# A change to a kernel

A Trainium2 kernel in raw Bass. Each change is traced through the code before it is run; then its result is given, and at the end why.

## The inputs

From the reference program:

~~~python
D_MODEL = 1024
BATCH = 1
SEQ = 256
DEPTH = 2
DEC_BATCH = 8
DEC_SEQ = 1
PAST_LEN = 2048
PAGE_SIZE = 128
POOL_WIDTH = D_MODEL // 2
POOL_WINDOWS = (2, 4, 8, 16)
N_POOL_GROUPS = len(POOL_WINDOWS)
POOL_GROUP = POOL_WIDTH // N_POOL_GROUPS
POOL_STATE = max(POOL_WINDOWS) - 1
SSM_WIDTH = D_MODEL // 2
SSM_GROUP = 16
N_SSM_GROUPS = SSM_WIDTH // SSM_GROUP
SSM_STATE = 64
DT_MIN = 1e-3
DT_MAX = 1e-1
IN_WIDTH = POOL_WIDTH + SSM_WIDTH + 2 * D_MODEL
D_FF = 11 * D_MODEL // 4
N_EXPERTS = 8
TOP_K = 2
D_FF_EXPERT = 7 * D_MODEL // 2
N_DENSE = (DEPTH + 1) // 2
N_MOE = DEPTH // 2
ALPHA = (2.0 * DEPTH) ** 0.25
BETA = (8.0 * DEPTH) ** -0.25
LN_EPS = 1e-5
kernel_name = "hybrid_pool_s5_deepnorm_moe_step"
~~~

The reference program's inputs, by name, type and shape:

~~~text
x_prompt: float32 [1, 256, 1024]
x_sample: float32 [8, 1, 1024]
state_pool: float32 [2, 8, 15, 512]
state_ssm_re: float32 [2, 8, 32, 64]
state_ssm_im: float32 [2, 8, 32, 64]
ln1_g: float32 [2, 1024]
ln1_b: float32 [2, 1024]
w_in: float32 [2, 1024, 3072]
b_in: float32 [2, 3072]
w_pool: float32 [2, 4, 128, 128]
pool_scale: float32 [2, 512]
lambda_re: float32 [2, 32, 64]
lambda_im: float32 [2, 32, 64]
log_dt: float32 [2, 32]
b_re: float32 [2, 32, 64, 16]
b_im: float32 [2, 32, 64, 16]
c_re: float32 [2, 32, 16, 64]
c_im: float32 [2, 32, 16, 64]
d_skip: float32 [2, 32, 16]
w_glu: float32 [2, 512, 512]
b_glu: float32 [2, 512]
w_proj_a: float32 [2, 512, 1024]
w_proj_b: float32 [2, 512, 1024]
w_out: float32 [2, 1024, 1024]
ln2_g: float32 [2, 1024]
ln2_b: float32 [2, 1024]
w_ffn_gate: float32 [1, 1024, 2816]
w_ffn_up: float32 [1, 1024, 2816]
w_ffn_down: float32 [1, 2816, 1024]
w_router: float32 [1, 1024, 8]
b_router: float32 [1, 8]
w_moe_gate: float32 [1, 8, 1024, 3584]
w_moe_up: float32 [1, 8, 1024, 3584]
w_moe_down: float32 [1, 8, 3584, 1024]
~~~

## The kernel

This version passes the check below. Parts that the changes do not touch are left out, as marked.

~~~python
import math
from contextlib import ExitStack
import concourse.bass as bass
from concourse import mybir
F32 = mybir.dt.float32
F32R = mybir.dt.float32r
I32 = mybir.dt.int32
ALU = mybir.AluOpType
ACT = mybir.ActivationFunctionType
AX = mybir.AxisListType
P = 128
D = 1024
KD = D // P
SEQ = 256
NDEC = 8
T = SEQ + NDEC
TILES = ((0, P), (P, P), (2 * P, NDEC))
DEPTH = 2
CHUNK = 8
NCH = SEQ // CHUNK
UC = NCH + NDEC
# ... lines 22 to 26 left out
NG = 32
# ... lines 28 to 32 left out
NFT = FF // P
NE = 8
FE = 7 * D // 2
FCH = 512
NFC = FE // FCH
ALPHA = (2.0 * DEPTH) ** 0.25
# ... lines 39 to 45 left out
NBANK = 8
MAXPASS = 3 * NE
# ... lines 48 to 54 left out
        for key, at in [(("ub", l), PW), (("ua", l), 0)] + [(("gate", l, n), PW + SW + 512 * n) for n in range(4)]:
# ... lines 56 to 75 left out
for _f in range(NFC + 1):
# ... lines 77 to 81 left out
def psum_plan():
    tiles = [(("x", k), "ad"[k % 2]) for k in range(KD)]
# ... lines 84 to 86 left out
    for l in range(DEPTH):
# ... lines 88 to 98 left out
        tiles += [(("pa", l, m), "d") for m in range(KD)]
        tiles += [(("y", l, i), "ad"[i % 2]) for i in range(NG // 4)]
        tiles += [(("yt", l, k), "a") for k in range(4)] + [(("ytd", l), "a"), (("state", l), "a"), (("stated", l), "a")]
        tiles += [(("glu", l, m), "a") for m in range(4)]
        tiles += [(("pb", l, m), "d") for m in range(KD)] + [(("out", l, m), "d") for m in range(KD)]
        tiles += [(("mean", l, 0), "d"), (("var", l, 0), "d")]
        if l == 0:
            for f in range(NFT):
                tiles += [(("fg", f), "a"), (("fu", f), "d")]
                if f == 3:
                    tiles += [(("ct", 1, r), "d") for r in range(2)]
# ... lines 110 to 116 stand in the diff
        self.keys = [k for k, _ in tiles]
        self.filled = {k: i + 1 for i, (k, _) in enumerate(tiles)}
        count = {"a": 0, "d": 0}
        self.emptied = {}
        for k, owner in tiles:
            count[owner] += 1
# ... lines 123 to 143 stand in the diff
            return ctx.enter_context(nc.sbuf_tensor(name, shape, dt))
        def sem(name):
            return ctx.enter_context(nc.semaphore(name))
# ... lines 147 to 153 stand in the diff
        colD = sb("colD", [P, 8])
        dskT = sb("dskT", [GC, DEPTH * NG])
        tiny = sb("tiny", [P, 20, DEPTH * NQ])
        powv = sb("powv", [P, 2, NQ, CHUNK])
        scr = sb("scr", [P, 2, NQ * NCH // 2])
        ident = sb("ident", [P, P])
        tri = sb("tri", [P, P])
        ones = sb("ones", [P, P])
        avg = sb("avg", [P, P])
        iota = sb("iota", [P, P])
        pmask = sb("pmask", [NDEC * PSTATE, 4, NDEC])
# ... lines 165 to 173 left out
        npass_i = sb("npass_i", [1, 1], I32)
# ... lines 175 to 177 left out
        with ExitStack() as early:
            def sb_early(name, shape):
                return early.enter_context(nc.sbuf_tensor(name, shape, F32))
# ... lines 181 to 195 left out
        xg_hi = sb("xg_hi", [P, KD, P], F32R)
        xg_lo = sb("xg_lo", [P, KD, P], F32R)
# ... lines 198 to 203 left out
        hT = wide_t[:, 0:NFT, :]
# ... lines 205 to 219 left out
        def block3(a, x, y, z=None):
            if z is None:
                return part(a, "p (x y) -> p x y", x=x, of=(x, y))
            return part(a, "p (x y z) -> p x y z", x=x, y=y, of=(x, y, z))
        toep = block3(0, NG, P)
        w1T = [block3(4096 + 2048 * r, NQ, P) for r in range(2)]
        vmat = [block3(8192 + 2304 * r, NQ, NPOW, GC) for r in range(2)]
        w1n = [block3(WORK + 2048 * r, NQ, CHUNK, GC) for r in range(2)]
        kern = block3(WORK, NG, P)
        utok = block3(WORK, NG, CHUNK, GC)
        ytok = block3(WORK, CHUNK, NG, GC)
        ucol = block3(WORK + 4096, NG, UC)
        sprev = [block3(WORK + 4096 + NG * UC + NQ * UC * r, NQ, UC) for r in range(2)]
        turned = [r_all[:, 4 * T + 512 * r:4 * T + 512 * r + 512].rearrange("p (q c) -> p q c", q=NQ) for r in range(2)]
        mixed = [wide[:, 20 * T + 512 * r:20 * T + 512 * r + 512].rearrange("p (q c) -> p q c", q=NQ) for r in range(2)]
# ... lines 235 to 258 stand in the diff
        dsk = r_all[0:DEPTH * NG, 3 * P:3 * P + GC]
        iota_i = r_all[:, 4 * P:5 * P].bitcast(I32)
        rows = [spool[0:PSTATE, :], rows_d[:, :]]
        bank = [ctx.enter_context(nc.psum_tensor(f"bank{i}", [P, 512], F32)) for i in range(NBANK)]
        landed = [sem(f"weights_landed{i}") for i in range(RING)]
        used = sem("weights_used")
        filled = sem("tiles_filled")
        emptied = {"a": sem("tiles_emptied_by_act"), "d": sem("tiles_emptied_by_dve")}
        x_in, prm_in, cols_in, layer_in, router_in, lnb_in, stored = map(
            sem, ("x_in", "params_in", "columns_in", "layer_in", "router_in", "lnb_in", "stored"))
        pool_step, dve_step = sem("gpsimd_step"), sem("dve_step")
        const_ready, prm_rows, prm_ready = sem("constants_ready"), sem("prm_rows_ready"), sem("params_transposed")
        exp_arg, exp_ready, trig_arg, trig_ready = map(sem, ("exp_arg", "exp_ready", "trig_arg", "trig_ready"))
        vmat_ready, w1n_ready = sem("vmat_ready"), sem("w1n_ready")
        kern_ready, toep_zero, toep_ready, utok_zero = map(sem, ("kern_ready", "toep_zero", "toep_ready", "utok_zero"))
        udec_ready = sem("udec_ready")
        gelu_arg, gelu_tanh, y_ready, ob_ready, m_ready = map(
            sem, ("gelu_arg", "gelu_tanh", "y_ready", "ob_ready", "merged_ready"))
        centred, squared, std_ready, norm_ready, x_next = map(
            sem, ("centred", "squared", "std_ready", "norm_ready", "x_next"))
        rows_out, states_out = sem("rows_out"), sem("states_out")
        sel_ready, rexp_arg, rexp_ready, npass_ready = map(
# ... lines 281 to 287 stand in the diff
            return bank[tiles.bank[key]]
        def wait_emptied(eng, key):
# ... lines 290 to 296 stand in the diff
            eng.wait_ge(emptied[owner],
                        i * per_pass.count[owner] + (tiles.count[owner] + n - back * per_pass.count[owner]))
        def landed_slot(eng, s, i):
            at = n_plan + s
            eng.wait_ge(landed[at % RING], i * (16 * PER_PASS // RING) + 16 * (at // RING + 1))
# ... lines 302 to 304 left out
        def load_columns(eng, which, signal):
            for at, name, n in which:
                src = w[name].rearrange("l n -> (l n)").rearrange("(r n) -> r n", n=P)[0:n, :]
                eng.dma_start(cols[at:at + n, :], src).then_inc(signal, 16)
        LAYER_DMAS = 10
        def all_passes(eng):
            eng.wait_ge(npass_ready, 1)
            return eng.Fori(0, eng.value_load(npass_i[0:1, 0:1], min_val=NE, max_val=MAXPASS))
        block = ctx.enter_context(nc.Block())
        @block.sync
        def _(sp):
# ... lines 316 to 345 left out
            sp.wait_ge(npass_ready, 1)
            npass = sp.value_load(npass_i[0:1, 0:1], min_val=NE, max_val=MAXPASS)
# ... lines 348 to 352 left out
        def _(pool):
            n_step = 0
            def step(ins):
                nonlocal n_step
                n_step += 1
                ins.then_inc(pool_step, 1)
                pool.wait_ge(pool_step, n_step)
            def ready(ins):
# ... lines 361 to 373 left out
            pool.memset(utok[NCH:UC, :, :, :], 0.0).then_inc(utok_zero, 1)
# ... lines 375 to 395 left out
            for l in range(DEPTH):
                pool.dma_start(pool_s[l, :, 0:PSTATE - 1, :].rearrange("b r n -> b (r n)"),
                               w["state_pool"][l, :, 1:PSTATE, :].rearrange("b r n -> b (r n)")).then_inc(stored, 16)
                if l == 1:
                    toeplitz(l)
                    pool.wait_ge(toep_ready, 16 * CHUNK * 2)
                    pool.memset(utok[NCH:UC, :, :, :], 0.0).then_inc(utok_zero, 1)
# ... lines 403 to 408 left out
                for r, (one, dec) in enumerate(((re_p, re_s), (im_p, im_s))):
                    pool.dma_start(one[l].rearrange("a g p -> (a g p)").rearrange("(q n) -> q n", n=P),
                                   srow_p[:, r, :]).then_inc(states_out, 16)
                    pool.dma_start(dec[l].rearrange("b g p -> (b g p)").rearrange("(q n) -> q n", n=P),
# ... lines 413 to 418 stand in the diff
                pool.wait_ge(y_out, h + 1)
                if m == P:
                    for jl in range(4):
                        pool.dma_start(y_prompt[0].rearrange("(c j) n -> j c n", j=CHUNK)[4 * h + jl],
                                       acc[32 * jl:32 * jl + 32, h, :]).then_inc(stored, 16)
                        n_stored += 1
                else:
                    pool.dma_start(y_sample.rearrange("b o n -> (b o) n"), acc[0:m, h, :]).then_inc(stored, 16)
# ... lines 427 to 431 left out
        def _(act):
# ... lines 433 to 450 left out
            for k in range(0, KD, 2):
                act.activation(xT[:, k, :], tile_in(act, ("x", k))[:, 0:T], ACT.Copy).then_inc(emptied["a"], 1)
# ... lines 453 to 459 left out
            act.activation(tiny[:, 7, :], tiny[:, 5, :], ACT.Sin, bias=consts[:, 1:2], scale=-1.0).then_inc(trig_ready, 1)
            def transposed_w1(l):
                for r in range(2):
                    for i in range(4):
                        act.activation(w1T[r][:, 4 * i:4 * i + 4, :],
                                       tile_in(act, ("w1t", l, r, i))[:, :].rearrange("p (q n) -> p q n", q=4),
                                       ACT.Copy).then_inc(emptied["a"], 1)
            def mixer(l):
                act.wait_ge(prm_ready, 3)
                for m in range(4):
                    ps = tile_in(act, ("ua", l, m))
                    bias = colT[:, C_BIN + 24 * l + m:C_BIN + 24 * l + m + 1]
                    act.activation(udec[:, m, :], ps[:, SEQ:T], ACT.Identity, bias=bias).then_inc(udec_ready, 1)
# ... lines 473 to 475 left out
                for i in range(3):
                    a, b = 12 * i, min(12 * i + 12, NG)
                    act.activation(ucol[:, a:b, :],
                                   tile_in(act, ("ut", l, i))[:, 0:(b - a) * UC].rearrange("p (g c) -> p g c", c=UC),
                                   ACT.Copy).then_inc(emptied["a"], 1)
# ... lines 481 to 483 left out
                for r in range(2):
                    act.activation(sprev[r][:, :, NCH:UC],
                                   tile_in(act, ("h0", l, r))[:, 0:P].rearrange("p (b q) -> p q b", q=NQ),
                                   ACT.Copy).then_inc(emptied["a"], 1)
                for s in range(2):
                    n = (PSTATE, NDEC)[s]
                    act.activation(rows[s], tile_in(act, ("rows", l, s))[0:n, :], ACT.Copy).then_inc(emptied["a"], 1)
                if l == 0:
                    transposed_w1(l)
                for g in range(4):
                    act.activation(oaT[:, g, :], tile_in(act, ("mix", l, g))[:, 0:T], ACT.Copy,
                                   scale=colD[:, 4 * l + g:4 * l + g + 1]).then_inc(emptied["a"], 1)
                for i in range(0, NG // 4, 2):
                    to = ytok.rearrange("p j (q h) c -> p h j q c", h=2)[0:UC, 0, :, 2 * i:2 * i + 4, :]
                    act.activation(to,
                                   tile_in(act, ("y", l, i))[0:UC, :].rearrange("p (g j c) -> p j g c", g=4, j=CHUNK),
                                   ACT.Copy).then_inc(emptied["a"], 1)
                for k in range(4):
                    ps = tile_in(act, ("yt", l, k))
                    act.activation(yT[:, k, 0:SEQ], ps[:, 0:SEQ], ACT.Copy, scale=0.5)
                    act.activation(gel[:, k, 0:SEQ], ps[:, 0:SEQ], ACT.Square, scale=math.sqrt(0.044715)).then_inc(emptied["a"], 1)
                ps = tile_in(act, ("ytd", l))[:, 0:4 * NDEC].rearrange("p (k b) -> p k b", k=4)
                act.activation(yT[:, :, SEQ:T], ps, ACT.Copy, scale=0.5)
                act.activation(gel[:, :, SEQ:T], ps, ACT.Square, scale=math.sqrt(0.044715)).then_inc(emptied["a"], 1)
                if l == 1:
                    act.wait_ge(states_out, 16 * 4)
                act.activation(srow_p[:, :, :], tile_in(act, ("state", l))[0:NQ, 0:2 * P]
                               .rearrange("p (r n) -> p r n", r=2), ACT.Copy).then_inc(emptied["a"], 1)
                act.activation(srow[:, :, :], tile_in(act, ("stated", l))[:, 0:2 * P]
                               .rearrange("p (r n) -> p r n", r=2), ACT.Copy).then_inc(emptied["a"], 1)
# ... lines 514 to 536 left out
            def dense_ffn():
                act.wait_ge(rows_out, 16 * 2)
                load_layer(1)
                for f in range(NFT):
                    if f >= 2:
                        wait_emptied(act, ("fu", f - 2))
                    act.activation(silu_f[:, f % 2, :], tile_in(act, ("fg", f))[:, 0:T], ACT.Silu)\
                        .then_inc(emptied["a"], 1)
                transposed_w1(1)
            mixer(0)
            layer_norm(0, 0)
            dense_ffn()
# ... lines 549 to 570 stand in the diff
                    act.wait_ge(used, i * PER_PASS + (n_plan + s - PAIRS + 1))
                    act.activation(w_hi[s % PAIRS][:, :], ring_slot[:, :], ACT.Copy).then_inc(w_hi_ready, 1)
                def hidden_hi(f):
                    g = (f - 2) % NFC
                    act.wait_ge(used, i * PER_PASS + (n_plan + PASS_SLOTS.index(("down", g, 1)) + 1
                                                      - (PER_PASS if f < 2 else 0)))
                    act.activation(hidT_hi[f % 2][:, :, :], pass_tile_in(act, ("hT", f), i)[:, :]
# ... lines 578 to 583 stand in the diff
                    if (what, h) == ("gate", 1):
# ... lines 585 to 602 stand in the diff
        def _(dve):
            n_step = 0
            def step(ins):
                nonlocal n_step
                n_step += 1
                ins.then_inc(dve_step, 1)
                dve.wait_ge(dve_step, n_step)
            def tt(out, a, b, op):
                return dve.tensor_tensor(out, a, b, op)
# ... lines 612 to 642 left out
            for k in range(1, KD, 2):
                dve.tensor_copy(xT[:, k, :], tile_in(dve, ("x", k))[:, 0:T]).then_inc(emptied["d"], 1)
# ... lines 645 to 739 left out
            def s5_outputs(l):
                c_wait = tiles.emptied[("ct", l, 1)][1]
# ... lines 742 to 747 left out
            def kernel_rows(l):
# ... lines 749 to 756 left out
                wait_emptied(dve, ("kern", l, NG // 4 - 1))
                tt(kern[0:GC, :, 0:GC], kern[0:GC, :, 0:GC], skip, ALU.add).then_inc(kern_ready, 1)
            def pooling(l):
# ... lines 760 to 774 left out
                for g, wd in enumerate(WINDOWS):
# ... lines 776 to 782 left out
                    ins = dve.scalar_tensor_tensor(out=poolT[:, g, SEQ:T], in0=pdec[:, g, :], scalar=1.0 / wd,
# ... lines 784 to 897 left out
            def dense_ffn():
                for f in range(NFT):
                    wait_emptied(dve, ("fg", f))
                    tt(hT[:, f, :], silu_f[:, f % 2, :], tile_in(dve, ("fu", f))[:, 0:T], ALU.mult)\
# ... lines 902 to 907 left out
                        s5_outputs(1)
                    if f == 14:
                        s5_inputs(1)
                kernel_rows(1)
# ... lines 912 to 917 stand in the diff
                ins.then_inc(ready, 1)
            def routing():
                (LG, EQ, SC, BEST, SECOND, SEL, GATE, POS, WAY) = route
                (M1, M2, DIFF, EX, DEN, W1, W2, MX) = small3[0], small3[1], small3[2], small3[3], small3[4], small3[5], \
                    small3[6], small3[7]
                def over_e(v):
                    return v.unsqueeze(2).to_broadcast([P, 3, NE])
                dve.tensor_copy(logit_rows[0:NE, :], tile_in(dve, ("logit",))[0:NE, 0:T]).then_inc(emptied["d"], 1)
# ... lines 926 to 929 left out
                ps = tile_in(dve, ("logits",))
                tt(LG[:, 0:2, :], ps[:, 0:2 * NE].rearrange("p (h e) -> p h e", e=NE),
                   brt[:, :].unsqueeze(1).to_broadcast([P, 2, NE]), ALU.add)
                tt(LG[0:NDEC, 2, :], ps[0:NDEC, 2 * NE:3 * NE], brt[0:NDEC, :], ALU.add).then_inc(emptied["d"], 1)
                wait_emptied(dve, ("logits",))
                for m, one in ((M1, BEST), (M2, SECOND)):
# ... lines 936 to 938 left out
                    step(dve.tensor_reduce(MX, SC, AX.X, ALU.max))
                    step(tt(one, SC, over_e(MX), ALU.is_equal))
                    if one is BEST:
                        step(dve.scalar_tensor_tensor(out=LG, in0=BEST, scalar=-3.0e38, in1=LG, op0=ALU.mult, op1=ALU.add))
                tt(SEL, BEST, SECOND, ALU.add).then_inc(sel_ready, 1)
                tt(DIFF, M2, M1, ALU.subtract).then_inc(rexp_arg, 1)
                dve.memset(pos_of, -1.0)
                dve.memset(gate_of, 0.0)
                dve.memset(POS, 0.0)
                step(dve.memset(sel_of, 0.0))
# ... lines 949 to 954 stand in the diff
                dve.tensor_reduce(MX[:, 0:1], ps[:, 3 * NE:4 * NE], AX.X, ALU.max).then_inc(emptied["d"], 1)
                wait_emptied(dve, ("pos",))
                for c, at in enumerate(rounds):
                    ins = dve.tensor_scalar(pos_of[:, :, at], POS, float(-P * c), None, ALU.add)
                step(ins)
                slots(pick, sel_of, 0, pick_ready)
                step(dve.tensor_scalar(DEN[:, 0:1], MX[:, 0:1], float(P), float(NE), ALU.is_gt, ALU.mult))
                step(dve.tensor_scalar(DEN[:, 1:2], MX[:, 0:1], float(2 * P), float(NE), ALU.is_gt, ALU.mult))
                step(tt(DEN[:, 0:1], DEN[:, 0:1], DEN[:, 1:2], ALU.add))
                dve.tensor_scalar(npass_i[0:1, 0:1], DEN[0:1, 0:1], float(NE), None, ALU.add).then_inc(npass_ready, 1)
                dve.wait_ge(npass_ready, 1)
                dve.wait_ge(rexp_ready, 1)
                step(dve.tensor_scalar(DEN, EX, 1.0, None, ALU.add))
                step(dve.reciprocal(W1, DEN))
                step(tt(W2, EX, W1, ALU.mult))
                tt(BEST, BEST, over_e(W1), ALU.mult)
# ... lines 971 to 984 stand in the diff
                    m = TILES[h][1]
                    part_ = acc[0:m, h, 512 * half:512 * half + 512]
                    tt(part_, part_, pass_tile_in(dve, ("scatter", s), i)[0:m, :], ALU.add).then_inc(emptied["d"], 1)
            def one_pass(i):
                def hidden_lo(f):
                    dve.wait_ge(hidT_hi_ready, i * NFC + (f + 1))
                    tt(hidT_lo[f % 2][:, :, :], pass_tile_in(dve, ("hT", f), i)[:, :]
                       .rearrange("p (f s) -> p f s", f=4), hidT_hi[f % 2][:, :, :], ALU.subtract)\
                        .then_inc(emptied["d"], 1)
                for s in range(PER_PASS):
# ... lines 995 to 1005 stand in the diff
                    if (what, h) == ("gate", 1) and f > 0:
                        hidden_lo(f - 1)
                    if (what, h) == ("up", 1):
                        wait_pass_emptied(dve, ("g", f), i)
# ... lines 1010 to 1026 stand in the diff
                    step(ins)
                    step(dve.bn_aggr(mv[0:m, h, :], stats[0:m, h, :]))
                dve.tensor_scalar(VAR, mv[:, :, 1], EPS, None, ALU.add).then_inc(fvar_ready, 1)
                dve.wait_ge(fstd_ready, 1)
                step(dve.reciprocal(Y, STD))
                rsqrt(Y, None, VAR, TMP)
                dve.wait_ge(lnb_in, 32)
                for h, (_, m) in enumerate(TILES):
                    row = acc[0:m, h, :]
                    step(dve.tensor_scalar(row, row, mv[0:m, h, 0:1], Y[0:m, h:h + 1], ALU.subtract, ALU.mult))
                    step(tt(row, row, lnb[0:m, 0, :], ALU.mult))
                    tt(row, row, lnb[0:m, 1, :], ALU.add).then_inc(y_out, 1)
            angles()
            s5_tables(0)
            mixer(0)
# ... lines 1042 to 1055 stand in the diff
            def mm(out, lhsT, rhs, start, stop, signal=None):
                ins = pe.matmul(out, lhsT, rhs, start=start, stop=stop, skip_group_check=True)
                if signal is not None:
                    ins.then_inc(signal, 1)
                elif owed[0]:
                    ins.then_inc(used, 1)
                    owed[0] = 0
                return ins
            def turn_over(out, in_, n, signal=None, at=0):
                ins = pe.transpose(out, in_, ident[at:at + n, at:at + n])
                if signal is not None:
# ... lines 1067 to 1070 left out
            def claim(key):
                i = tiles.filled[key] - 1
                if i >= NBANK:
                    wait_emptied(pe, tiles.keys[i - NBANK])
                return bank[tiles.bank[key]]
            def slot(key):
                i = slot_of[key]
                _, _, k, n = plan[i]
# ... lines 1079 to 1136 left out
            def mixer(l):
# ... lines 1138 to 1203 left out
                for i in range(NG // 4):
                    ps = claim(("y", l, i))
                    half = i % 2
# ... lines 1207 to 1214 left out
                wait_emptied(pe, ("y", l, NG // 4 - 2))
                wait_emptied(pe, ("y", l, NG // 4 - 1))
# ... lines 1217 to 1241 left out
            def keep_warm(key, n):
                wait_emptied(pe, key)
                for _ in range(n):
                    mm(bank[tiles.bank[key]][:, 0:P], ident[:, :], ident[:, :], True, True)
# ... lines 1246 to 1305 left out
            for i in range(6):
                h, half = i // 2, i % 2
                at, m = TILES[h]
                ps = claim(("xtok", i))
                for kk in range(4):
                    turn_over(ps[0:m, P * kk:P * kk + P], xT[:, 4 * half + kk, at:at + m], P, filled if kk == 3 else None)
            pe.wait_ge(sel_ready, 1)
            pe.wait_ge(const_ready, 11)
            ps = claim(("pos",))
            for h in range(4):
                m = TILES[h][1] if h < 3 else P
                for hh in range(min(h + 1, 3)):
                    mk = TILES[hh][1]
                    mat = tri if hh == h else ones
                    mm(ps[0:m, NE * h:NE * h + NE], mat[0:mk, 0:m], route[5][0:mk, hh, :], hh == 0, hh == min(h, 2),
                       filled if h == 3 and hh == 2 else None)
# ... lines 1322 to 1338 stand in the diff
                at = same.index(key)
                wait_pass_emptied(pe, same[at - 1], i, back=int(at == 0))
                return bank[b]
            def split_slot(what, f, h, i):
                s = PASS_SLOTS.index((what, f, h))
                pe.wait_ge(w_lo_ready, i * PER_PASS + (s + 1))
                k = 2 if what == "down" else 4
                return [v[s % PAIRS][:, :].rearrange("p (k n) -> p k n", k=k) for v in (w_hi, w_lo)]
            def mm_split(out, x, wt, start, stop, signal, ends_slot):
                mm(out, x[0], wt[0], start, False)
                mm(out, x[0], wt[1], False, False)
                mm(out, x[1], wt[0], False, stop, through(signal) if ends_slot else signal)
# ... lines 1351 to 1361 stand in the diff
                    ps = claim_in_pass((name, f), i)
                    for h in range(2):
                        wt = split_slot(what, f, h, i)
                        for kk in range(4):
                            k = 4 * h + kk
                            mm_split(ps[:, :], (xg_hi[:, k, :], xg_lo[:, k, :]), (wt[0][:, kk, :], wt[1][:, kk, :]),
                                     k == 0, k == KD - 1, filled if k == KD - 1 else None, kk == 3)
                def hidden_transposed(f):
                    wait_pass_emptied(pe, ("u", f), i)
                    ps = claim_in_pass(("hT", f), i)
                    for n in range(4):
                        turn_over(ps[:, P * n:P * n + P], hid_e[f % 2][:, P * n:P * n + P], P, filled if n == 3 else None)
                def down(f):
                    if f == 0:
                        for n in range(2):
                            claim_in_pass(("ye", n), i)
                    wait_pass_emptied(pe, ("hT", f), i)
                    steps = [(h, kk, n) for h in range(2) for kk in range(2) for n in range(2)]
                    if f == NFC - 1:
                        steps = [(h, kk, n) for n in range(2) for h in range(2) for kk in range(2)]
                    wt = [None, None]
                    for h, kk, n in steps:
                        if wt[h] is None:
                            wt[h] = split_slot("down", f, h, i)
                        k = 2 * h + kk
                        end = f == NFC - 1 and k == 3
# ... lines 1388 to 1413 stand in the diff
            with pe.Fori(0, npass) as i:
                one_pass(i)
            scatter(npass)
_OUTS = [(1, SEQ, D), (NDEC, 1, D), (DEPTH, 1, PSTATE, PW), (DEPTH, 1, NG, NS), (DEPTH, 1, NG, NS),
         (DEPTH, NDEC, PSTATE, PW), (DEPTH, NDEC, NG, NS), (DEPTH, NDEC, NG, NS)]
def kernel(**inputs):
    import numpy as _np
    import concourse.bacc as _bacc
    from concourse.bass_utils import run_bass_kernel_spmd as _run
# ... lines 1423 to 1432 left out
~~~

## The check

Each version is built for the chip and then run in the instruction-level simulator with its race detector on. The run must end, and the outputs must be finite and agree with the reference within bounds. A version can fail by a data race, a semaphore race, a deadlock, NaN or inf, wrong values, a read of memory that it has not written, or a refusal by the build. The simulator fills memory that was never written with NaN and refuses most reads of bytes that still belong to an earlier tile.

## Change 1, to the kernel above

~~~diff
--- before.py
+++ after.py
@@ -110,7 +110,6 @@
             tiles += s5_matrices(1)
             tiles += [(("down", m), "d") for m in range(KD)] + [(("mean", l, 1), "d"), (("var", l, 1), "d")]
     tiles += [(("logit",), "d"), (("logits",), "d")] + [(("xtok", i), "a") for i in range(6)] + [(("pos",), "d")]
-    tiles += [(("gather0", 0), "d"), (("gather0", 1), "d")]
     return tiles
 class Tiles:
     def __init__(self, tiles):
@@ -123,21 +122,35 @@
             self.emptied[k] = (owner, count[owner])
         self.count = count
         self.bank = {k: i % NBANK for i, k in enumerate(self.keys)}
-PASS_TILES = [(("scatter", _s), "d", (7, 6, 4, 5)[_s % 4]) for _s in range(6)]
-for _f in range(NFC):
-    PASS_TILES += [(("g", _f), "a", 2 * (_f % 2)),
-                   (("hT", _f - 1), "d", 6 + (_f - 1) % 2) if _f > 0 else (("spread",), "a", 7),
+PASS_TILES = [(("g", 0), "a", 0)]
+PASS_TILES += [(("scatter", _s), "d", (7, 6, 4, 5, 2, 3)[_s]) for _s in range(6)]
+PASS_TILES += [(("u", 0), "d", 1), (("spread",), "d", 7)]
+for _f in range(1, NFC):
+    PASS_TILES += [(("g", _f), "a", 2 * (_f % 2)), (("hT", _f - 1), "d", 6 + (_f - 1) % 2),
                    (("u", _f), "d", 2 * (_f % 2) + 1)]
-PASS_TILES += [(("hT", NFC - 1), "d", 6 + (NFC - 1) % 2), (("gather", 0), "d", 2), (("gather", 1), "d", 3)]
-PASS_TILES += [(("ye", 0), "a", 4), (("ye", 1), "d", 5)]
+PASS_TILES += [(("hT", NFC - 1), "d", 6 + (NFC - 1) % 2)]
+CARRIED = [(("gather", 0), "d", 2), (("gather", 1), "d", 3), (("ye", 0), "d", 4), (("ye", 1), "d", 5)]
+class PassTiles:
+    def __init__(self):
+        order = PASS_TILES + CARRIED
+        self.keys = [k for k, _, _ in order]
+        self.bank = {k: b for k, _, b in order}
+        self.filled = {k: i + 1 for i, k in enumerate(self.keys)}
+        self.count = {"a": 0, "d": len(CARRIED)}
+        self.emptied = {}
+        for k, owner, _ in PASS_TILES:
+            self.count[owner] += 1
+            self.emptied[k] = (owner, self.count[owner])
+        for i, (k, owner, _) in enumerate(CARRIED):
+            self.emptied[k] = (owner, self.count[owner] + i + 1)
 def trunk_kernel(nc, w, outs):
     y_prompt, y_sample, pool_p, re_p, im_p, pool_s, re_s, im_s = outs
     plan = weight_plan(w)
     n_plan = len(plan)
     slot_of = {key: i for i, (key, _, _, _) in enumerate(plan)}
     tiles = Tiles(psum_plan())
-    per_pass = Tiles([(k, owner) for k, owner, _ in PASS_TILES])
-    pass_bank = {k: b for k, _, b in PASS_TILES}
+    per_pass = PassTiles()
+    pass_bank = per_pass.bank
     assert PER_PASS % RING == 0
     with ExitStack() as ctx:
         def sb(name, shape, dt=F32):
@@ -147,7 +160,17 @@
         ring = [sb(f"weights{i}", [P, SLOT]) for i in range(RING)]
         WORK = 8 * 1024 + 2 * NQ * NPOW * GC
         prod_size = NQ * NPOW * GC
-        ssm = sb("ssm", [P, WORK + 4096 + 2 * NG * UC])
+        SSM = WORK + 4096 + 2 * NG * UC
+        with ExitStack() as shared:
+            ssm = shared.enter_context(nc.sbuf_tensor("ssm", [P, SSM], F32))
+        xtok_hi = sb("xtok_hi", [P, 3, D], F32R)
+        xtok_lo = sb("xtok_lo", [P, 3, D], F32R)
+        y_hi = sb("y_hi", [P, D], F32R)
+        y_lo = sb("y_lo", [P, D], F32R)
+        pick = sb("pick", [P, 3, P], F32R)
+        spread = sb("spread", [P, 3 * P], F32R)
+        ROUTER = 2 * 3 * D + 2 * D + 2 * 3 * P
+        sb("rest_of_ssm", [P, SSM - ROUTER])
         prmT = sb("prmT", [P, 96])
         colT = sb("colT", [P, C_END])
         colH = sb("colH", [P, C_END])
@@ -235,24 +258,22 @@
         gel = block3(WORK + 4096, 4, T)
         std4 = block3(WORK + 4096, 4, T)
         silu_f = block3(WORK + 4096 + 4 * T, 2, T)
-        xtok = block3(0, 3, D)
-        acc = block3(3072, 3, D)
-        silu_e = [ssm[:, 7168 + 512 * i:7680 + 512 * i] for i in range(2)]
-        hid_e = [ssm[:, 8192 + 512 * i:8704 + 512 * i] for i in range(2)]
-        y_e = ssm[:, 10240:11264]
-        pick = block3(11264, 3, P)
-        pickg = block3(11648, 3, P)
-        logit_rows = ssm[:, 16000:16000 + T]
-        spread = ssm[:, 12032:12032 + T]
+        acc = block3(8960, 3, D)
+        silu_e = [ssm[:, 12032 + 512 * i:12544 + 512 * i] for i in range(2)]
+        hid_e = [ssm[:, 13056 + 512 * i:13568 + 512 * i] for i in range(2)]
+        pickg = block3(14080, 3, P)
+        lnb = block3(14464, 2, D)
         NR = MAXPASS + 1
-        pos_of = block3(12800, 3, NR)
-        sel_of = block3(12900, 3, NR)
-        gate_of = block3(13000, 3, NR)
-        lnb = block3(13312, 2, D)
-        route = [block3(15400 + 24 * i, 3, NE) for i in range(9)]
-        small3 = [ssm[:, 15700 + 4 * i:15703 + 4 * i] for i in range(16)]
-        stats = block3(15800, 3, 12)
-        mv = block3(15840, 3, 2)
+        pos_of = block3(17960, 3, NR)
+        sel_of = block3(18040, 3, NR)
+        gate_of = block3(18120, 3, NR)
+        route = [block3(18200 + 24 * i, 3, NE) for i in range(9)]
+        small3 = [ssm[:, 18420 + 4 * i:18423 + 4 * i] for i in range(16)]
+        stats = block3(18500, 3, 12)
+        mv = block3(18540, 3, 2)
+        gslot = ssm[:, 18560:18561]
+        logit_rows = ssm[:, 18600:18600 + T]
+        assert 8960 == ROUTER
         prm = r_all[0:96, 0:P]
         dtrow = r_all[0:96, P:P + 2]
         cols = r_all[0:C_END, 2 * P:3 * P]
@@ -281,7 +302,10 @@
             sem, ("sel_ready", "router_exp_arg", "router_exp_ready", "npass_ready"))
         pick_ready, pickg_ready = sem("pick_ready"), sem("pickg_ready")
         w_hi_ready, w_lo_ready = sem("w_hi_ready"), sem("w_lo_ready")
-        xg_hi_ready, hidT_hi_ready, scatter_zero = map(sem, ("xg_hi_ready", "hidT_hi_ready", "scatter_zero"))
+        xg_hi_ready, hidT_hi_ready = map(sem, ("xg_hi_ready", "hidT_hi_ready"))
+        router_zero, gslot_zero = map(sem, ("router_tiles_zero", "gslot_zero"))
+        xtok_hi_ready, xtok_lo_ready, xtok_lo_of_pool, y_hi_ready, spread_ready = map(
+            sem, ("xtok_hi_ready", "xtok_lo_ready", "xtok_lo_of_pool", "y_hi_ready", "spread_ready"))
         fvar_ready, fstd_ready, y_out = sem("final_var"), sem("final_std"), sem("final_y")
         def tile_in(eng, key):
             eng.wait_ge(filled, tiles.filled[key])
@@ -290,7 +314,11 @@
             owner, n = tiles.emptied[key]
             eng.wait_ge(emptied[owner], n)
         def pass_tile_in(eng, key, i):
-            eng.wait_ge(filled, i * len(per_pass.keys) + (len(tiles.keys) + per_pass.filled[key]))
+            eng.wait_ge(filled, i * len(per_pass.keys) + (len(tiles.keys) + len(CARRIED) + per_pass.filled[key]))
+            return bank[pass_bank[key]]
+        def carried_tile_in(eng, key, i):
+            eng.wait_ge(filled, i * len(per_pass.keys)
+                        + (len(tiles.keys) + len(CARRIED) + per_pass.filled[key] - len(per_pass.keys)))
             return bank[pass_bank[key]]
         def wait_pass_emptied(eng, key, i, back=0):
             owner, n = per_pass.emptied[key]
@@ -413,6 +441,19 @@
                                    srow[:, r, :]).then_inc(states_out, 16)
                 n_stored += 1
             pool.wait_ge(x_next, 3 * KD)
+            pool.memset(xtok_hi[:, 2, :].bitcast(F32), 0.0).then_inc(router_zero, 1)
+            pool.memset(xtok_lo[:, 2, :].bitcast(F32), 0.0).then_inc(router_zero, 1)
+            pool.memset(pick[:, 2, :].bitcast(F32), 0.0).then_inc(router_zero, 1)
+            pool.memset(spread[:, :].bitcast(F32), 0.0).then_inc(router_zero, 1)
+            pool.memset(y_hi[:, :].bitcast(F32), 0.0).then_inc(router_zero, 1)
+            pool.memset(y_lo[:, :].bitcast(F32), 0.0).then_inc(router_zero, 1)
+            pool.wait_ge(router_zero, 6)
+            for i in range(3, 6):
+                h, half = i // 2, i % 2
+                m, at = TILES[h][1], slice(512 * half, 512 * half + 512)
+                pool.wait_ge(emptied["a"], tiles.count["a"] - 6 + (i - 2))
+                pool.tensor_tensor(xtok_lo[0:m, h, at], acc[0:m, h, at], xtok_hi[0:m, h, at], ALU.subtract)\
+                    .then_inc(xtok_lo_of_pool, 1)
             for i, name in enumerate(("ln2_g", "ln2_b")):
                 pool.dma_start(lnb[:, i, :], w[name][DEPTH - 1].partition_broadcast(P)).then_inc(lnb_in, 16)
             for h, (_, m) in enumerate(TILES):
@@ -549,22 +590,34 @@
             layer_norm(0, 1)
             mixer(1)
             layer_norm(1, 0)
-            for i in range(6):
+            def token_rows(i):
                 h, half = i // 2, i % 2
                 m = TILES[h][1]
-                ps, at = tile_in(act, ("xtok", i)), slice(512 * half, 512 * half + 512)
-                act.activation(xtok[0:m, h, at], ps[0:m, :], ACT.Copy).then_inc(emptied["a"], 1)
+                return slice(0, m), h, slice(512 * half, 512 * half + 512), tile_in(act, ("xtok", i))[0:m, :]
+            act.wait_ge(router_zero, 1)
+            for i in range(6):
+                p, h, at, ps = token_rows(i)
+                act.activation(xtok_hi[p, h, at], ps, ACT.Copy).then_inc(xtok_hi_ready, 1)
+                if i >= 3:
+                    act.activation(acc[p, h, at], ps, ACT.Copy).then_inc(emptied["a"], 1)
+            act.wait_ge(xtok_lo_ready, 3)
+            for i in range(3):
+                p, h, at, ps = token_rows(i)
+                act.activation(acc[p, h, at], ps, ACT.Copy).then_inc(emptied["a"], 1)
             act.wait_ge(rexp_arg, 1)
             act.activation(small3[3], small3[2], ACT.Exp).then_inc(rexp_ready, 1)
-            wait_emptied(act, ("xtok", 5))
-            for h, (_, m) in enumerate(TILES):
-                act.activation(acc[0:m, h, :], xtok[0:m, h, :], ACT.Copy)
-            def gathered_hi(ps, n):
-                act.activation(xg_hi[:, 4 * n:4 * n + 4, :], ps[:, :].rearrange("p (k s) -> p k s", k=4), ACT.Copy)\
-                    .then_inc(xg_hi_ready, 1)
             act.wait_ge(rows_out, 16 * 2 * DEPTH)
-            for n in range(2):
-                gathered_hi(tile_in(act, ("gather0", n)), n)
+            def gathered_hi(i):
+                for n in range(2):
+                    ps = carried_tile_in(act, ("gather", n), i)
+                    act.activation(xg_hi[:, 4 * n:4 * n + 4, :], ps[:, :].rearrange("p (k s) -> p k s", k=4), ACT.Copy)\
+                        .then_inc(xg_hi_ready, 1)
+            def output_hi(i):
+                for n in range(2):
+                    if n == 0:
+                        act.wait_ge(gslot_zero, 1)
+                    act.activation(y_hi[:, 512 * n:512 * n + 512], carried_tile_in(act, ("ye", n), i)[:, :], ACT.Copy,
+                                   scale=gslot).then_inc(y_hi_ready, 1)
             def one_pass(i):
                 def weights_hi(s):
                     ring_slot = landed_slot(act, s, i)
@@ -578,6 +631,10 @@
                                    .rearrange("p (f s) -> p f s", f=4), ACT.Copy).then_inc(hidT_hi_ready, 1)
                 for s, (what, f, h) in enumerate(PASS_SLOTS):
                     weights_hi(s)
+                    if s == 0:
+                        gathered_hi(i)
+                    if s == 1:
+                        output_hi(i)
                     if s < 2:
                         continue
                     what, f, h = PASS_SLOTS[s - 2]
@@ -585,18 +642,17 @@
                         wait_pass_emptied(act, ("u", (f - 2) % NFC), i, back=int(f < 2))
                         act.activation(silu_e[f % 2], pass_tile_in(act, ("g", f), i)[:, :], ACT.Silu)\
                             .then_inc(emptied["a"], 1)
-                        if f == 0:
-                            act.activation(spread, pass_tile_in(act, ("spread",), i)[:, 0:T], ACT.Copy)\
-                                .then_inc(emptied["a"], 1)
-                        else:
+                        if f > 0:
                             hidden_hi(f - 1)
+                    if (what, f, h) == ("up", 0, 1):
+                        act.activation(spread[:, 0:T], pass_tile_in(act, ("spread",), i)[:, 0:T], ACT.Sign)\
+                            .then_inc(spread_ready, 1)
                 hidden_hi(NFC - 1)
-                for n in range(2):
-                    gathered_hi(pass_tile_in(act, ("gather", n), i), n)
-                act.activation(y_e[:, 0:512], pass_tile_in(act, ("ye", 0), i)[:, :], ACT.Copy, scale=1.0 / ALPHA)\
-                    .then_inc(emptied["a"], 1)
-            with all_passes(act) as i:
+            act.wait_ge(npass_ready, 1)
+            npass = act.value_load(npass_i[0:1, 0:1], min_val=NE, max_val=MAXPASS)
+            with act.Fori(0, npass) as i:
                 one_pass(i)
+            output_hi(npass)
             act.wait_ge(fvar_ready, 1)
             act.activation(small3[11], small3[10], ACT.Sqrt).then_inc(fstd_ready, 1)
         @block.vector
@@ -912,6 +968,8 @@
                 residual(("down",), 1.0 / ALPHA)
                 layer_norm(0, 1)
             def slots(out, weight, i, ready):
+                if ready is pick_ready:
+                    dve.wait_ge(router_zero, 3)
                 for h, (_, m) in enumerate(TILES):
                     ins = dve.tensor_scalar(out[0:m, h, :], iota[0:m, :], pos_of[0:m, h, bass.ds(i, 1)],
                                             weight[0:m, h, bass.ds(i, 1)], ALU.is_equal, ALU.mult)
@@ -949,6 +1007,12 @@
                 rounds = [slice(NE * c, NE * c + NE) for c in range(3)]
                 for at in rounds:
                     dve.tensor_copy(sel_of[:, :, at], SEL)
+                for i in range(3):
+                    h, half = i // 2, i % 2
+                    m, at = TILES[h][1], slice(512 * half, 512 * half + 512)
+                    dve.wait_ge(xtok_hi_ready, i + 1)
+                    tt(xtok_lo[0:m, h, at], tile_in(dve, ("xtok", i))[0:m, :], xtok_hi[0:m, h, at], ALU.subtract)\
+                        .then_inc(xtok_lo_ready, 1)
                 ps = tile_in(dve, ("pos",))
                 dve.tensor_copy(POS[:, 0:2, :], ps[:, 0:2 * NE].rearrange("p (h e) -> p h e", e=NE))
                 dve.tensor_copy(POS[0:NDEC, 2, :], ps[0:NDEC, 2 * NE:3 * NE])
@@ -971,14 +1035,21 @@
                 step(tt(SECOND, SECOND, over_e(W2), ALU.mult))
                 step(tt(GATE, BEST, SECOND, ALU.add))
                 for at in rounds:
-                    dve.tensor_copy(gate_of[:, :, at], GATE)
-                dve.memset(spread, 0.0)
-                dve.memset(y_e, 0.0).then_inc(scatter_zero, 1)
-            def gathered_lo(ps, n, count):
-                dve.wait_ge(xg_hi_ready, count)
-                at = slice(4 * n, 4 * n + 4)
-                tt(xg_lo[:, at, :], ps[:, :].rearrange("p (k s) -> p k s", k=4), xg_hi[:, at, :], ALU.subtract)\
-                    .then_inc(emptied["d"], 1)
+                    dve.tensor_scalar(gate_of[:, :, at], GATE, 1.0 / ALPHA, None, ALU.mult)
+                dve.memset(gslot, 0.0).then_inc(gslot_zero, 1)
+                dve.wait_ge(gslot_zero, 1)
+            def gathered_lo(i):
+                for n in range(2):
+                    dve.wait_ge(xg_hi_ready, i * 2 + (n + 1))
+                    at = slice(4 * n, 4 * n + 4)
+                    tt(xg_lo[:, at, :], carried_tile_in(dve, ("gather", n), i)[:, :].rearrange("p (k s) -> p k s", k=4),
+                       xg_hi[:, at, :], ALU.subtract).then_inc(emptied["d"], 1)
+            def output_lo(i):
+                for n in range(2):
+                    at = slice(512 * n, 512 * n + 512)
+                    dve.wait_ge(y_hi_ready, i * 2 + (n + 1))
+                    dve.scalar_tensor_tensor(out=y_lo[:, at], in0=carried_tile_in(dve, ("ye", n), i)[:, :], scalar=gslot,
+                                             in1=y_hi[:, at], op0=ALU.mult, op1=ALU.subtract).then_inc(emptied["d"], 1)
             def scattered(i, steps):
                 for s in steps:
                     h, half = s % 3, s // 3
@@ -995,11 +1066,16 @@
                     dve.wait_ge(w_hi_ready, i * PER_PASS + (s + 1))
                     tt(w_lo[s % PAIRS][:, :], ring[(n_plan + s) % RING][:, :], w_hi[s % PAIRS][:, :], ALU.subtract)\
                         .then_inc(w_lo_ready, 1)
-                    if s < 3:
-                        scattered(i, (2 * s, 2 * s + 1))
+                    if s == 0:
+                        gathered_lo(i)
                     if s == 1:
+                        output_lo(i)
                         wait_pass_emptied(dve, ("spread",), i, back=1)
                         slots(pickg, gate_of, i, pickg_ready)
+                    if s == 3:
+                        scattered(i, (0, 1))
+                    if s == 4:
+                        scattered(i, (2, 3, 4, 5))
                     if s < 2:
                         continue
                     what, f, h = PASS_SLOTS[s - 2]
@@ -1010,17 +1086,16 @@
                         wait_pass_emptied(dve, ("hT", (f - 2) % NFC), i, back=int(f < 2))
                         tt(hid_e[f % 2], silu_e[f % 2], pass_tile_in(dve, ("u", f), i)[:, :], ALU.mult)\
                             .then_inc(emptied["d"], 1)
+                        if f == 0:
+                            dve.wait_ge(spread_ready, i + 1)
+                            dve.tensor_reduce(gslot, pass_tile_in(dve, ("spread",), i)[:, 0:T], AX.X, ALU.max)\
+                                .then_inc(emptied["d"], 1)
                         if f == 2:
                             slots(pick, sel_of, i + 1, pick_ready)
                 hidden_lo(NFC - 1)
-                for n in range(2):
-                    gathered_lo(pass_tile_in(dve, ("gather", n), i), n, i * 2 + (n + 3))
-                dve.tensor_scalar(y_e[:, 512:1024], pass_tile_in(dve, ("ye", 1), i)[:, :], 1.0 / ALPHA, None, ALU.mult)\
-                    .then_inc(emptied["d"], 1)
             def final_norm(n_done):
                 VAR, STD, Y, TMP = small3[10], small3[11], small3[12], small3[13]
                 dve.wait_ge(emptied["d"], n_done)
-                step(dve.memset(mv, 1.0))
                 for h, (_, m) in enumerate(TILES):
                     for half in range(2):
                         ins = dve.bn_stats(stats[0:m, h, 6 * half:6 * half + 6], acc[0:m, h, 512 * half:512 * half + 512])
@@ -1042,14 +1117,15 @@
             dense_ffn()
             mixer(1)
             routing()
-            gathered_lo(tile_in(dve, ("gather0", 0)), 0, 1)
-            gathered_lo(tile_in(dve, ("gather0", 1)), 1, 2)
             dve.wait_ge(npass_ready, 1)
             npass = dve.value_load(npass_i[0:1, 0:1], min_val=NE, max_val=MAXPASS)
             with dve.Fori(0, npass) as i:
                 one_pass(i)
+            dve.memset(mv[:, :, 0], 1.0).then_inc(emptied["d"], 1)
+            dve.memset(mv[:, :, 1], 1.0).then_inc(emptied["d"], 1)
+            output_lo(npass)
             scattered(npass, range(6))
-            final_norm(npass * per_pass.count["d"] + (tiles.count["d"] + 6))
+            final_norm(npass * per_pass.count["d"] + (tiles.count["d"] + len(CARRIED) + 6))
         @block.tensor
         def _(pe):
             owed = [0]
@@ -1322,17 +1398,22 @@
             def gather_tile(ps, n):
                 for kk in range(4):
                     k = 4 * n + kk
-                    for h, (_, m) in enumerate(TILES):
-                        mm(ps[:, P * kk:P * kk + P], xtok[0:m, h, P * k:P * k + P], pick[0:m, h, :],
-                           h == 0, h == 2, filled if kk == 3 and h == 2 else None)
-            keep_warm(("xtok", 5), 8)
+                    for h in range(3):
+                        for x in (xtok_hi, xtok_lo):
+                            mm(ps[:, P * kk:P * kk + P], x[:, h, P * k:P * k + P], pick[:, h, :],
+                               h == 0 and x is xtok_hi, h == 2 and x is xtok_lo,
+                               filled if kk == 3 and h == 2 and x is xtok_lo else None)
+            keep_warm(("logits",), 8)
+            for owner in "ad":
+                pe.wait_ge(emptied[owner], tiles.count[owner])
+            pe.wait_ge(router_zero, 6)
+            pe.wait_ge(xtok_lo_ready, 3)
+            pe.wait_ge(xtok_lo_of_pool, 3)
             pe.wait_ge(pick_ready, 1)
             for n in range(2):
-                gather_tile(claim(("gather0", n)), n)
-            keep_warm(("xtok", 5), 10)
-            for owner in "ad":
-                pe.wait_ge(emptied[owner], tiles.count[owner])
-            pe.wait_ge(scatter_zero, 1)
+                gather_tile(bank[pass_bank[("gather", n)]], n)
+            for n in range(2):
+                mm(bank[pass_bank[("ye", n)]][:, :], spread[:, 0:P], y_hi[:, 512 * n:512 * n + 512], True, True, filled)
             def claim_in_pass(key, i):
                 b = pass_bank[key]
                 same = [k for k in per_pass.keys if pass_bank[k] == b]
@@ -1351,11 +1432,12 @@
             def scatter(i):
                 for s in range(6):
                     h, half = s % 3, s // 3
-                    at, m = TILES[h]
                     if h == 0:
                         wait_pass_emptied(pe, ("ye", half), i, back=1)
                     ps = claim_in_pass(("scatter", s), i)
-                    mm(ps[0:m, :], spread[:, at:at + m], y_e[:, 512 * half:512 * half + 512], True, True, filled)
+                    for y in (y_hi, y_lo):
+                        mm(ps[:, :], spread[:, P * h:P * h + P], y[:, 512 * half:512 * half + 512], y is y_hi, y is y_lo,
+                           filled if y is y_lo else None)
             def one_pass(i):
                 def products(name, f):
                     what = {"g": "gate", "u": "up"}[name]
@@ -1388,26 +1470,27 @@
                         mm_split(bank[4 + n][:, :], (hidT_hi[f % 2][:, k, :], hidT_lo[f % 2][:, k, :]),
                                  [v[:, kk, 512 * n:512 * n + 512] for v in wt[h]], f == 0 and k == 0, end,
                                  filled if end else None, kk == 1 and n == 1)
-                scatter(i)
                 wait_pass_emptied(pe, ("gather", 1), i, back=1)
                 for f in range(NFC):
                     products("g", f)
+                    if f == 0:
+                        scatter(i)
+                    else:
+                        hidden_transposed(f - 1)
+                    products("u", f)
                     if f == 0:
                         pe.wait_ge(pickg_ready, i + 1)
                         ps = claim_in_pass(("spread",), i)
                         for h, (at, m) in enumerate(TILES):
                             turn_over(ps[:, at:at + m], pickg[0:m, h, :], m, filled if h == 2 else None)
                     else:
-                        hidden_transposed(f - 1)
-                    products("u", f)
-                    if f > 0:
                         down(f - 1)
                 hidden_transposed(NFC - 1)
                 pe.wait_ge(pick_ready, i + 2)
                 for n in range(2):
                     gather_tile(claim_in_pass(("gather", n), i), n)
                 down(NFC - 1)
-                mm(bank[pass_bank[("scatter", 0)]][0:1, 0:1], ident[0:1, 0:1], ident[0:1, 0:1], True, True)
+                mm(bank[pass_bank[("scatter", 0)]][:, 0:2], spread[:, 0:P], pick[:, 0, 0:2], True, True)
                 assert not owed[0]
             pe.wait_ge(npass_ready, 1)
             npass = pe.value_load(npass_i[0:1, 0:1], min_val=NE, max_val=MAXPASS)
~~~

### Trace

1. Hunks in order.
 - `psum_plan` drops the two `gather0` tiles.
 - `PASS_TILES` is reordered to begin with `("g", 0)`. `CARRIED` holds gather 0/1 and ye 0/1 on banks 2-5. `PassTiles` computes fill and empty counts.
 - `ssm` is re-covered by `xtok_hi/lo`, `y_hi/lo`, `pick`, `spread`, and the `block3` offsets move.
 - Semaphores `router_zero`, `gslot_zero`, `xtok_*`, `y_hi_ready`, `spread_ready` are added and `scatter_zero` goes. `pass_tile_in` gains `len(CARRIED)`, and `carried_tile_in` is new.
 - Pool zeroes the router tiles and computes three `xtok_lo` pieces.
 - ACT writes `xtok_hi`, `acc`, `y_hi`, and `spread` by Sign.
 - DVE writes `xtok_lo`, `gslot`, `y_lo`, moves the scatters to s = 3 and 4, and has two memsets of `mv` after the loop.
 - PE gathers in hi/lo halves, fills four carried tiles ahead of the loop, moves `scatter(i)` behind `products("g", 0)`, and widens the closing dummy matmul.

2. Overlay of `ssm`. `vmat` at 8192 with stride 2304 gives NQ·NPOW·GC = 2304, so WORK = 12800. UC = 40, so SSM = 12800+4096+2560 = 19456. ROUTER = 6144+2048+768 = 8960, as asserted. acc is 8960-12032, `hid_e` ends at 14080, `pickg` at 14464, `lnb` at 16512, `mv` at 18546, and `logit_rows` runs 18600-18864. Nothing overlaps. `gel` and `std4` (16896-17952) miss `lnb` and `pos_of`. Growth is nil.

3. Who writes the new tiles before their first read? Pool waits `x_next, 3 * KD`, which is past `layer_norm(1, 0)`, so the old `toep`/`w1T` readers are done. ACT waits `router_zero` 1 (the `xtok_hi` memset), `slots` waits 3 (`pick` is third), and PE waits 6. Unused partitions of row h=2 are therefore zero.

4. Do ACT and DVE collide on the xtok banks? For i = 0..2 ACT copies to `xtok_hi`, DVE subtracts after `xtok_hi_ready` i+1, and ACT returns to the bank only after `xtok_lo_ready, 3`. For i = 3..5 only ACT touches PSUM. Pool waits `tiles.count["a"] - 6 + (i - 2)`, so count-5 at i=3, and the first `emptied["a"]` increment in that loop is indeed i=3's. The PSUM page of the Trainium skill makes any ACT/DVE overlap in one bank and quadrant an error; these waits prevent it.

5. Does routing deadlock? DVE raises `rexp_arg`, then waits for `xtok_hi`, which ACT supplies without needing DVE. ACT then waits `xtok_lo_ready` and `rexp_arg`, both raised. The chain closes.

6. Carried tiles before the loop. PE signals `filled` twice in `gather_tile` and twice in the ye matmuls: 4 = `len(CARRIED)`. One pass has 1+6+2+18+1 = 28 keys plus 4, so 32. `carried_tile_in` for gather 0 at i=0 waits tiles+4+29-32 = tiles+1, which is right.

7. Fill order inside a pass: g0 (1), scatters (2-7), u0 (8), spread (9), then g, hT, u for f=1..6, hT 6, gather 0/1, ye 0/1. The PE code issues in that order. At i=0 scatter 0's target is tiles+4+2, and g0 supplies the first of those two. A middle pass adds 32 to each side.

8. Empty counts. Owner d has 4 carried plus 21, so 25 per pass. DVE empties gather (1, 2), ye (3, 4), scatter (5-10), u0 (11), spread (12), matching `PassTiles`. Owner a counts only the seven g tiles. The six scatter banks 7, 6, 4, 5, 2, 3 are distinct, so PE can fill all six before DVE reaches s = 3, and u0 (bank 1) proceeds. Spread on bank 7 waits for scatter 0, emptied at s = 3; g1 on bank 2 waits for scatter 4, emptied at s = 4. No cycle appears in the loop.

9. `spread` and `gslot`. ACT writes `spread` after the spread tile is filled, which follows `scatter(i)` on PE. DVE reads the bank only after `spread_ready`. PE's claim of hT1 on bank 7 waits for spread emptied, so the dummy matmul and the next scatter read a finished `spread`. ACT's next read of `gslot` follows the ye fill, which follows that same wait. These close.

10. After the loop. DVE issues two memsets on `emptied["d"]`, standing for the gather tiles nobody drains, then `output_lo(npass)` makes 4. PE's `scatter(npass)` waits for ye 0 at tiles+25·npass+3, which is met. The empty total 4+6 matches `len(CARRIED) + 6` in `final_norm`.

11. Do the fills match there too? DVE runs `scattered(npass, range(6))`, whose wait is `pass_tile_in(dve, ("scatter", s), i)`: `i * len(per_pass.keys) + (len(tiles.keys) + len(CARRIED) + per_pass.filled[key])`. With `filled` for scatter s equal to s+2, the targets are base+2 to base+7, where base = tiles+4+32·npass.

12. What raises `filled` past base? PE's code after the loop is only `scatter(npass)`, with one signal per s (`filled if y is y_lo else None`): base+1 to base+6. No g0 is issued after the loop, though the key order places g0 ahead of the scatters. In the old order the scatters held positions 1 to 6, so the old tail agreed. The two stand-in memsets make up `emptied` only; nothing stands in for g0 on `filled`.

13. By hand: s=0 waits base+2, met when PE fills scatter 1; s=4 waits base+6, met by the last fill. s=5 waits base+7, and the count stays at base+6. The closing dummy matmul in `one_pass` carries no `filled` signal, and the four carried fills are already in base. DVE stops there, so `final_norm` never raises `fvar_ready`, ACT waits on it before the final square root, and Pool waits on `y_out`.

14. Weighing. The slot ownership, banks and overlay close on the printed lines; PAIRS and `through` are left out, but nothing found depends on them. The missing fill is certain on every schedule and for every `npass`. The forecast is a hang of the vector queue at the last scatter, after the expert loop has run.

Verdict before the run: it deadlocks (chance of passing: 4 in 100).

### Result

The version deadlocked.

~~~text
DeadlockException: Deadlock detected!
simulate(): machine quiescent with 7 timeline(s) still parked — deadlock:
  The program has branches, so an instruction said to be still to come may never run.
  Core 0: DVE is stuck at I-3737 (TensorTensor, kernel.py:667): tiles_filled (Sem107) is 540 and must be >= 541. Everything found on this core that adds to it has run; PE I-7725 (Matmult, kernel.py:1133) is the last in program order.
  Core 0: PE is stuck at I-7735 (EventSemaphore, just after kernel.py:1133): barrier_Pool_Activation_PE_DVE_SP_release (Sem97) is 0 and must be >= 1. PL I-7742 (EventSemaphore) would add 4, but comes 13 instructions after I-1249, where PL is stuck.
  Core 0: PL is stuck at I-1249 (DMACopy, kernel.py:463): final_y (Sem164) is 0 and must be >= 1. DVE I-3775 (TensorTensor, kernel.py:667) would add 1, but comes 20 instructions after I-3737, where DVE is stuck; 2 more instructions would add to it.
  Core 0: ACT is stuck at I-2099 (Activation, kernel.py:657): final_var (Sem162) is 0 and must be >= 1. DVE I-3758 (TensorScalarPtr, kernel.py:1104) would add 1, but comes 11 instructions after I-3737, where DVE is stuck.
  Core 0: SP is stuck at I-7739 (EventSemaphore): barrier_Pool_Activation_PE_DVE_SP_release (Sem97) is 0 and must be >= 1. PL I-7742 (EventSemaphore) would add 4, but comes 13 instructions after I-1249, where PL is stuck.
~~~

## Trying a fix

Steps 11 to 13 found this fault. The vector queue's wait for 541 with `tiles_filled` at 540 is scatter 5 waiting for base+7 at base+6. `final_y`, `final_var` and the barrier follow. Reordering `PASS_TILES` put `("g", 0)` first; a repair must supply its fill in the tail.

~~~diff
--- before.py
+++ after.py
@@ -1497,4 +1497,5 @@
             with pe.Fori(0, npass) as i:
                 one_pass(i)
+            mm(claim_in_pass(("g", 0), npass)[:, 0:2], spread[:, 0:P], pick[:, 0, 0:2], True, True, filled)
             scatter(npass)
 _OUTS = [(1, SEQ, D), (NDEC, 1, D), (DEPTH, 1, PSTATE, PW), (DEPTH, 1, NG, NS), (DEPTH, 1, NG, NS),
~~~

The stand-in raises `filled` to base+1, so the six scatters reach base+2 to base+7, exactly what DVE awaits. Bank 0 is claimed after ACT emptied g6, and `spread` and `pick` are finished, with the same operands as the closing dummy matmul. No wait on `emptied["a"]` needs a tail g0. The fill order is one PE queue's. What remains is a race or a wrong value in the final norm, hidden by the hang. Chance of passing: 86 in 100.

The patched version passed the check.

The pass confirms that the loop's tail, the final norm and the stores run to the end with outputs in bounds; the patched version was not run on a chip. The patch cures the fault. Its claim of bank 0 adds no new order, since g6's emptying already precedes PE's last `hidden_transposed`. It gives up nothing of the change and adds one two-column matmul whose product is discarded. Supplying the fill is not the only repair, as the try says it must be: tail waits lowered by one would match the six fills as well.

## Why change 1 failed

A wait for an absolute count can end only if that many increments are issued, so a tail that uses `pass_tile_in` must supply every fill placed before its own tiles. That follows from `per_pass.filled`. Before the change the scatters stood first in `PASS_TILES`, so a tail made of scatters alone matched the numbering.

A chip would be harmed too (not run): the Trainium skill's page on debugging hangs lists unsatisfiable semaphore waits as a cause of kernel hangs.

The trace in hindsight. The forecast of a deadlock was right, and steps 11 to 13 decided it. Recounted and found to hold: the 32 keys of step 6, the 25 vector empties per pass of step 8, and ye 0 at tiles + 25·npass + 3 in step 10. The first run already carried the vector queue past routing and the loop, which bears out steps 5 and 8. The patched version's pass bears out step 10 through the final norm. Step 3 leans on left-out lines for the readers of `toep` and `w1T` and for what raises `x_next`; neither run reported anything there.

To carry over. When tiles inside a loop are reordered and waits use each tile's position as an absolute count, recount any tail after the loop that issues only some of those tiles: every earlier position that the tail skips needs a stand-in on the fill count, and on the empty count where a later wait includes it, or the tail's wait targets must be lowered to match.
